# A change to a kernel

A Trainium2 kernel in Tile for eight cores. Each change is traced through the code before it is run; then its result is given, and at the end why.

## The inputs

From the reference program:

~~~python
D_MODEL = 2048
BATCH = 1
SEQ = 256
DEPTH = 1
N_MIXERS = 2
EPS = 1e-6
ML_HEADS = 8
ML_DQK = 128
ML_DV = 256
ML_CHUNK = 64
GATE_CAP = 15.0
SW_HEADS = 32
SW_KV_HEADS = 4
SW_HEAD_DIM = 64
SW_WINDOW = 128
SW_BLOCK = 128
D_FF = 5632
CONV_WIDTH = 3
kernel_name = "hybrid_mlstm_swa_convffn_adaln"
_drawn_inputs = setup_float32
def setup_float32(seed: int = 0) -> dict:
    key = jax.random.key(0)
    ks = jax.random.split(key, 24)
    D, F = D_MODEL, D_FF
    H = ML_HEADS
    ml_in = 2 * H * ML_DQK + 2 * H * ML_DV + 2 * H
    sw_in = (SW_HEADS + 2 * SW_KV_HEADS) * SW_HEAD_DIM
    def nrm(k, shape, scale):
        return jax.random.normal(k, shape, jnp.float32) * scale
    f_bias = jnp.linspace(3.0, 6.0, H, dtype=jnp.float32)
    gate_bias = jnp.concatenate([nrm(ks[4], (H,), 0.1), f_bias + nrm(ks[5], (H,), 0.1)])
    return {
        "x": nrm(ks[0], (BATCH, SEQ, D), 1.0),
        "c": nrm(ks[1], (BATCH, D), 1.0),
        "l0_w_mod": nrm(ks[2], (D, 6 * D), 0.5 * D ** -0.5),
        "l0_b_mod": nrm(ks[3], (6 * D,), 0.01),
        "l0_w_in": nrm(ks[6], (D, ml_in), D ** -0.5),
        "l0_gate_bias": gate_bias,
        "l0_h_norm": 1.0 + nrm(ks[7], (H * ML_DV,), 0.02),
        "l0_w_out": nrm(ks[8], (H * ML_DV, D), (H * ML_DV) ** -0.5),
        "l0_w_up": nrm(ks[9], (D, 2 * F), D ** -0.5),
        "l0_conv_w": nrm(ks[10], (CONV_WIDTH, 2 * F), CONV_WIDTH ** -0.5),
        "l0_conv_b": nrm(ks[11], (2 * F,), 0.01),
        "l0_w_down": nrm(ks[12], (F, D), F ** -0.5),
        "l1_w_mod": nrm(ks[13], (D, 6 * D), 0.5 * D ** -0.5),
        "l1_b_mod": nrm(ks[14], (6 * D,), 0.01),
        "l1_w_qkv": nrm(ks[15], (D, sw_in), D ** -0.5),
        "l1_q_norm": 1.0 + nrm(ks[16], (SW_HEAD_DIM,), 0.02),
        "l1_k_norm": 1.0 + nrm(ks[17], (SW_HEAD_DIM,), 0.02),
        "l1_sinks": nrm(ks[18], (SW_HEADS,), 1.0),
        "l1_w_out": nrm(ks[19], (SW_HEADS * SW_HEAD_DIM, D), (SW_HEADS * SW_HEAD_DIM) ** -0.5),
        "l1_w_up": nrm(ks[20], (D, 2 * F), D ** -0.5),
        "l1_conv_w": nrm(ks[21], (CONV_WIDTH, 2 * F), CONV_WIDTH ** -0.5),
        "l1_conv_b": nrm(ks[22], (2 * F,), 0.01),
        "l1_w_down": nrm(ks[23], (F, D), F ** -0.5),
    }
def setup_float32(seed=0):
    import zlib
    import numpy as np
    out = dict(_drawn_inputs(seed))
    spreads = {}
    factors = {'l0_b_mod': 4.938, 'l0_h_norm': 78.974, 'l0_conv_b': 87.613}
    for name, (base, spread) in spreads.items():
        noise = np.random.default_rng([zlib.crc32(name.encode()), seed]).standard_normal(out[name].shape)
        drawn = base * np.exp(spread * noise) if base else spread * noise
        out[name] = __import__('jax').numpy.asarray(drawn.astype(out[name].dtype))
    for name, factor in factors.items():
        out[name] = (out[name] * factor).astype(out[name].dtype)
    return out
def setup_inputs():
    return {k: jnp.asarray(v).astype(jnp.bfloat16) for k, v in setup_float32(0).items()}
~~~

## The kernel

This version passes the check below.

~~~python
import concourse.bass as bass
import concourse.tile as tile
from concourse import mybir
from concourse.libnrt import PhysicalAddress, get_dma_mask_from_physical, logical_to_physical_core_id
from concourse.masks import make_identity
BF = mybir.dt.bfloat16
F32 = mybir.dt.float32
ACT = mybir.ActivationFunctionType
ALU = mybir.AluOpType
D = 2048
S = 256
NH = 8
DK = 128
DV = 256
FF = 5632
FC = FF // 8
KT = D // 128
EPS = 1e-6
CAP = 15.0
GROUPS = [list(range(8))]
def input_shard_spec():
    return {}
def kernel(tc, ins, outs):
    nc = tc.nc
    with nc.allow_non_contiguous_dma(reason="per-core column slices"), nc.allow_low_precision(
        reason="bf16 operands"
    ):
        _body(tc, nc, ins, outs[0])
def _body(tc, nc, ins, out):
    x_d = ins["x"]
    w_mod = ins["l0_w_mod"]
    w_in = ins["l0_w_in"]
    w_out = ins["l0_w_out"]
    w_up = ins["l0_w_up"]
    w_down = ins["l0_w_down"]
    pe, act, dve, pool, sp = nc.tensor, nc.scalar, nc.vector, nc.gpsimd, nc.sync
    ET = mybir.EngineType
    with (
        tc.sbuf_pool(name="per", bufs=1) as per,
        tc.sbuf_pool(name="wk", bufs=2) as wk,
        tc.sbuf_pool(name="wmp", bufs=3) as wmp,
        tc.psum_pool(name="pm", bufs=5) as pm,
        tc.psum_pool(name="pt", bufs=3) as pt,
        tc.manual_schedule(engines={ET.PE, ET.Activation, ET.DVE, ET.Pool, ET.SP}),
    ):
        def P(shape, dt, name):
            return per.tile(shape, dt, name=name)
        ev0 = P([128, 8, 20], F32, "ev0")
        ev1 = [P([128, 8, 2, 128], BF, f"ev1_{h}") for h in range(2)]
        U = 129
        NU = 2 * U + 2
        ev2 = P([128, 2, 8, NU], BF, "ev2")
        PIECES = [(0, 0, 256), (1, 0, 128), (1, 128, 128)]
        ev3 = [P([128, 8, n], BF, f"ev3_{i}") for i, (_, _, n) in enumerate(PIECES)]
        ev4 = [P([128, 8, 256], BF, f"ev4_{t}") for t in range(2)]
        qkx = P([128, 3, S], BF, "qkx")
        shared = [ev0, qkx, *ev1, ev2, *ev3, *ev4]
        history = []
        last = [4]
        held = []
        def load(dst, src, depth=4):
            depth = last[0] = max(depth, last[0] - 1)
            i = sp.dma_start(out=dst, in_=src)
            while held:
                tc.add_manual_dep(i.ins, held.pop(), mybir.DependencyInfo(
                    mybir.DependencyClass.Sync, mybir.DependencyReason.DATA), reason="let an exchange go first")
            if len(history) >= depth:
                tc.add_manual_dep(i.ins, history[-depth], mybir.DependencyInfo(
                    mybir.DependencyClass.Sync, mybir.DependencyReason.DATA), reason="bounded load queue")
            history.append(i.ins.name)
        c16 = P([16, 128], BF, "c16")
        act.dma_start(out=c16[:], in_=ins["c"][0, :].rearrange("(k p) -> k p", p=128))
        xr = per.tile([128, 2, D], BF, name="xr", tag="big8")
        def load_x(t):
            for h in range(2):
                load(xr[:, t, h * 1024:(h + 1) * 1024], x_d[0, t * 128:(t + 1) * 128, h * 1024:(h + 1) * 1024])
        load_x(0)
        load_x(1)
        pid = nc.partition_id(engines=[ET.SP, ET.Pool, ET.DVE])
        act.preload_act_table_set("natural_log_exp_and_others")
        wmod_v = w_mod.rearrange("(k p) (s n) -> p k s n", p=128, s=6)
        def load_mod_part(w, seg, k, end, step):
            while k < end:
                n = KT - k if KT - k == 4 else step
                load(w[:, k:k + n, :], wmod_v[:, k:k + n, seg, bass.ds(pid * 256, 256)])
                k += n
        def load_mod(seg, step=4, end=KT):
            w = wmp.tile([128, KT, 256], BF, name=f"wm{seg}", tag="wm")
            load_mod_part(w, seg, 0, end, step)
            return w
        wsc1 = load_mod(1)
        wsh1 = load_mod(0)
        idb = P([128, 128], BF, "idb")
        make_identity(nc, idb[:])
        st = P([14, 128], BF, "st")
        pool.dma_start(out=st[0:12, :], in_=ins["l0_b_mod"].rearrange("(s n) -> s n", s=6)[:, bass.ds(pid * 256, 256)]
                       .rearrange("s (j p) -> s j p", p=128))
        pool.dma_start(out=st[12:14, :], in_=ins["l0_h_norm"][bass.ds(pid * 256, 256)].rearrange("(j p) -> j p", p=128))
        gb = P([128, 2], BF, "gb")
        pool.dma_start(out=gb[:], in_=ins["l0_gate_bias"].rearrange("(a h) -> a h", h=8)[:, bass.ds(pid, 1)]
                       .rearrange("a h -> (a h)").partition_broadcast(128))
        win_v = w_in.rearrange("(k p) n -> p k n", p=128)
        mine0 = P([128, 20], F32, "mine0")
        pool.dma_start(out=mine0[:, 4:20].bitcast(BF).rearrange("p (k n) -> p k n", k=2),
                       in_=win_v[:, bass.ds(pid * 2, 2), 6144:6160])
        xs = P([128, 2, 256], BF, "xs")
        for t in range(2):
            pool.tensor_copy(xs[:, t, :], xr[:, t, bass.ds(pid * 256, 256)])
        epst = P([128, 1], F32, "epst")
        dve.memset(epst[:], EPS)
        idf = P([128, 128], F32, "idf")
        make_identity(nc, idf[:])
        maskT = P([128, 128], BF, "maskT")
        dve.memset(maskT[:], 0.0)
        pool.affine_select(out=maskT[:], in_=maskT[:], compare_op=ALU.is_ge, fill=-30000.0,
                           base=0, pattern=[[1, 128]], channel_multiplier=-1)
        tri = P([128, 128], BF, "tri")
        dve.memset(tri[:], 1.0)
        pool.affine_select(out=tri[:], in_=tri[:], compare_op=ALU.is_ge, fill=0.0,
                           base=0, pattern=[[1, 128]], channel_multiplier=-1)
        zer = P([128, 512], BF, "zer")
        dve.memset(zer[:], 0.0)
        win = per.tile([128, KT * 784], BF, name="win", tag="win")
        wqk = win[:, KT * 16:KT * 272].rearrange("p (k n) -> p k n", k=KT)
        wv = win[:, KT * 272:KT * 528].rearrange("p (k n) -> p k n", k=KT)
        wo = win[:, KT * 528:KT * 784].rearrange("p (k n) -> p k n", k=KT)
        qk0 = (pid // 2) * 256 + (pid % 2) * 1024
        def load_qk(k0, k1):
            for k in range(k0, k1, 2):
                load(wqk[:, k:k + 2, :], win_v[:, k:k + 2, bass.ds(qk0, 256)], 7)
        load_qk(0, 10)
        wout = P([128, KT, 256], BF, "wout")
        wu = P([128, 2, KT, 512], BF, "wu")
        wuc = P([128, 2, KT, 256], BF, "wuc")
        wup_v = w_up.rearrange("(k p) (a n) -> p k a n", p=128, a=2)
        def load_up(c, a, chunks):
            for k, n in chunks:
                dst = wu[:, a, k:k + n, c * 256:(c + 1) * 256] if c < 2 else wuc[:, a, k:k + n, :]
                load(dst, wup_v[:, k:k + n, a, bass.ds(pid * FC + min(c * 256, FC - 256), 256)])
        wd = per.tile([128, 6, D], BF, name="wd", tag="win")
        def load_rest():
            for c in range(3):
                for a in range(2):
                    if c or a:
                        load_up(c, a, [(k, 4) for k in range(0, KT, 4)])
            for k in range(5):
                for h in range(2):
                    w = D // 2
                    load(wd[:, k, h * w:(h + 1) * w], w_down[bass.ds(pid * FC + k * 128, 128), h * w:(h + 1) * w])
            for lo in (0, 64):
                load(wd[lo:lo + 64, 5, :], w_down[bass.ds(pid * FC + 640, 64), :])
            return load_mod(5)
        v1 = P([128, 2, 256], BF, "v1")
        aT = P([128, 6, S], BF, "aT")
        onesb = P([128, 1], BF, "onesb")
        onesbb = P([128, 128], BF, "onesbb")
        negf = P([1, 128], BF, "negf")
        with tc.collective(replica_groups=GROUPS, shared_outs=[b[:] for b in shared], sems=14) as cc:
            sems = list(cc.sems)
            def exchange(dst, src, pattern, rearrange=False):
                sem = sems.pop(0)
                kw = dict(rearrange=pattern) if rearrange else dict(repeat=pattern)
                cc.remote_dma_broadcast_einops(dst, src, remote_sem=sem, **kw)
                cc.wait_inc(sem, 16, acquire=[dst])
            def point_to_point(target, dst, src, engines):
                sem = sems.pop(0)
                for arm in tc.SwitchCoreId([ET.Pool], n=512):
                    rank = arm.logical % 8
                    to = logical_to_physical_core_id(arm.logical - rank + target(rank), arm.node_id_4, trn_type="TRN2")
                    mask, n = 0, 0
                    for e in range(16):
                        if n < engines and get_dma_mask_from_physical(arm.pa.phys, to) >> e & 1:
                            mask, n = mask | 1 << e, n + 1
                    assert n == engines
                    pa = PhysicalAddress.from_phys(to, node_id=arm.node_id_4)
                    cc.remote_dma(dst(rank), src(rank), remote_sem=sem, pid=pa.pnc, routing_id=pa.rid, dma_engine_mask=mask)
                return sem
            pc = pt.tile([128, 16], BF, name="pc", tag="t")
            pe.transpose(pc[:], c16[:], idb[0:16, 0:16])
            ce = wk.tile([128, 16], F32, name="ce")
            act.activation(ce[:], pc[:], ACT.Exp, scale=-1.0)
            dve.tensor_scalar(ce[:], ce[:], 1.0, None, ALU.add)
            dve.reciprocal(ce[:], ce[:])
            sc = P([128, 16], BF, "sc")
            scf = P([128, 16], F32, "scf")
            dve.tensor_tensor(scf[:], ce[:], pc[:], ALU.mult)
            dve.tensor_copy(sc[:], scf[:])
            dve.memset(onesb[:], 1.0)
            dve.memset(onesbb[:], 1.0)
            dve.memset(negf[:], -1.0)
            xnT = P([128, KT, S], BF, "xnT")
            def warm(n):
                pw = pt.tile([128, 512], F32, name="pw", tag="t")
                for _ in range(n):
                    pe.matmul(pw[:], idb[:], zer[:], start=True, stop=True)
            def gemv_start(w):
                ps = [pt.tile([128, 1], F32, name="pg", tag="t") for _ in range(2)]
                for g in range(4):
                    gemv_part(ps, w, g)
                return ps
            def gemv_part(ps, w, g):
                for j in range(2):
                    for k in range(4 * g, 4 * g + 4):
                        pe.matmul(ps[j][:], w[:, k, j * 128:(j + 1) * 128], sc[:, k:k + 1], start=k == 0, stop=k == KT - 1)
            def gemv_end(ps, dst, seg):
                for j in range(2):
                    b = cols[:, seg * 2 + j:seg * 2 + j + 1]
                    if j:
                        act.activation(dst[:, j:j + 1], ps[j][:], ACT.Identity, bias=b)
                    else:
                        i = dve.tensor_scalar(dst[:, j:j + 1], ps[j][:], b, None, ALU.add)
                return i.ins.name
            def gemv(w, dst, seg, psum=pt):
                ps = psum.tile([128, 2], F32, name="pg", tag="t" if psum is pt else "m")
                for j in range(2):
                    for k in range(KT):
                        pe.matmul(ps[:, j:j + 1], w[:, k, j * 128:(j + 1) * 128], sc[:, k:k + 1], start=k == 0, stop=k == KT - 1)
                return dve.tensor_tensor(dst, ps[:], cols[:, seg * 2:seg * 2 + 2], ALU.add).ins.name
            def squares(t):
                ss = wk.tile([128, 2], F32, name="ss")
                for h in range(2):
                    junk = xnT[:, 12:16, :].rearrange("p k t -> p (k t)")
                    act.activation(junk, xr[:, t, h * 1024:(h + 1) * 1024], ACT.Square, accum_out=ss[:, h:h + 1])
                return ss
            def root(ss):
                s1 = wk.tile([128, 1], F32, name="s1")
                dve.tensor_tensor(s1[:], ss[:, 0:1], ss[:, 1:2], ALU.add)
                act.activation(s1[:], s1[:], ACT.Ln, scale=1.0 / D, bias=epst[:])
                act.activation(s1[:], s1[:], ACT.Exp, scale=-0.5)
                return s1
            def normalise(t, h, s1):
                dve.tensor_scalar(xr[:, t, h * 512:(h + 1) * 512], xr[:, t, h * 512:(h + 1) * 512], s1[:], None, ALU.mult)
            def trans(t, k):
                px = pt.tile([128, 4, 128], BF, name="px", tag="t")
                for i in range(4):
                    pe.transpose(px[:, i, :], xr[:, t, (k + i) * 128:(k + i + 1) * 128], idb[:])
                return px
            def evac_x(t, g, px, eng=dve):
                dst = xnT[:, 4 * g:4 * g + 4, t * 128:(t + 1) * 128]
                if eng is act:
                    act.activation(dst, px[:], ACT.Copy)
                else:
                    dve.tensor_copy(dst, px[:])
            cols = P([128, 14], F32, "cols")
            pst = pt.tile([128, 14], BF, name="pst", tag="t")
            warm(6)
            pe.transpose(pst[:], st[:], idb[0:14, 0:14])
            s1 = root(squares(0))
            dve.tensor_copy(cols[:], pst[:])
            dve.tensor_scalar(cols[:, 2:4], cols[:, 2:4], 1.0, None, ALU.add)
            dve.tensor_scalar(cols[:, 8:10], cols[:, 8:10], 1.0, None, ALU.add)
            ss1 = squares(1)
            for g in range(4):
                normalise(0, g, s1)
            pxs0 = []
            for g in range(4):
                pxs0.append(trans(0, 4 * g))
                if g == 2:
                    s1 = root(ss1)
                if g > 0:
                    evac_x(0, g - 1, pxs0[g - 1])
            for g in range(4):
                normalise(1, g, s1)
                if g == 0:
                    evac_x(0, 3, pxs0[3])
            pg0 = gemv_start(wsc1)
            pg1 = [pm.tile([128, 1], F32, name="pg", tag="m") for _ in range(2)]
            for g in range(3):
                evac_x(1, g, trans(1, 4 * g), act if g == 1 else dve)
                if g == 0:
                    gemv_end(pg0, mine0[:, 2:4], 1)
                gemv_part(pg1, wsh1, g)
            gemv_part(pg1, wsh1, 3)
            last_mod = gemv_end(pg1, mine0[:, 0:2], 0)
            evac_x(1, 3, trans(1, 12))
            warm(3)
            exchange(ev0[:], mine0[:], "R p f -> S p R f")
            held.append(last_mod)
            load_qk(10, KT)
            for k in range(0, KT, 4):
                load(wv[:, k:k + 4, :], win_v[:, k:k + 4, bass.ds(2048 + pid * 256, 256)])
            for k in range(0, KT, 4):
                load(wo[:, k:k + 4, :], win_v[:, k:k + 4, bass.ds(4096 + pid * 256, 256)])
            wout_v = w_out.rearrange("(k p) n -> p k n", p=128)
            for k, n in ((0, 3), (3, 3), (6, 3), (9, 3), (12, 4)):
                load(wout[:, k:k + n, :], wout_v[:, k:k + n, bass.ds(pid * 256, 256)], 5)
            wmg1 = load_mod(2)
            wsc2 = load_mod(4, 3, 12)
            ccol = P([44, 128], BF, "ccol")
            pool.memset(ccol[:], 0.0)
            for j in range(4):
                src = (ins["l0_conv_w"][j] if j < 3 else ins["l0_conv_b"]).rearrange("(a f) -> a f", a=2)
                r0 = j * 11
                pool.dma_start(out=ccol[r0:r0 + 10, :], in_=src[:, bass.ds(pid * FC, 640)].rearrange("a (t p) -> a t p", p=128))
                pool.dma_start(out=ccol[r0 + 10:r0 + 11, :], in_=src[:, bass.ds(pid * FC + 640, 64)])
            hmT = xnT
            def modulate(eng, dst, src, k):
                r, j = k // 2, k % 2
                if eng is act:
                    act.activation(dst, src, ACT.Identity, scale=ev0[:, r, 2 + j:3 + j], bias=ev0[:, r, j:j + 1])
                else:
                    eng.tensor_scalar(dst, src, ev0[:, r, 2 + j:3 + j], ev0[:, r, j:j + 1], ALU.mult, ALU.add)
            pgt = [pt.tile([128, 16], F32, name=f"pgt{t}", tag="t") for t in range(2)]
            pq = [pm.tile([128, S], F32, name=f"pq{a}", tag="m") for a in range(2)]
            for k in range(KT):
                modulate(act if k % 3 == 2 else dve, hmT[:, k, :], xnT[:, k, :], k)
                for t in range(2):
                    pe.matmul(pgt[t][:], hmT[:, k, t * 128:(t + 1) * 128], ev0[:, k // 2, 4 + k % 2 * 8:12 + k % 2 * 8].bitcast(BF), start=k == 0, stop=k == KT - 1)
                for a in range(2):
                    pe.matmul(pq[a][:], wqk[:, k, a * 128:(a + 1) * 128], hmT[:, k, :], start=k == 0, stop=k == KT - 1)
            gq = P([128, 2, 2], F32, "gq")
            for t in range(2):
                dve.tensor_tensor(gq[:, t, :], pgt[t][:].rearrange("p (a h) -> p a h", a=2)[:, :, bass.ds(pid, 1)]
                                  .rearrange("p a h -> p (a h)"), gb[:], ALU.add)
            act.activation(qkx[:, 0, :], pq[0][:], ACT.Copy, scale=DK ** -0.25)
            dve.tensor_scalar(qkx[:, 2, :], pq[1][:], DK ** -0.25, None, ALU.mult)
            swap = point_to_point(lambda rank: rank ^ 1, lambda rank: qkx[:, 1, :], lambda rank: qkx[:, 2 - 2 * (rank & 1), :], 16)
            cc.wait_inc(swap, 16, acquire=[qkx[:, 1, :]])
            pv = [pm.tile([128, 256], F32, name=f"pv{t}", tag="m") for t in range(2)]
            def v_proj(u0, u1):
                for k in range(2 * u0, 2 * u1):
                    for t in range(2):
                        pe.matmul(pv[t][:], hmT[:, k, t * 128:(t + 1) * 128], wv[:, k, :], start=k == 0, stop=k == KT - 1)
            v_proj(0, 4)
            gf = gq[:].rearrange("p t c -> p (t c)")
            ge = P([128, 4], F32, "ge")
            act.activation(ge[:], gf, ACT.Exp, scale=-2.0 / CAP)
            dve.tensor_scalar(ge[:], ge[:], 1.0, None, ALU.add)
            dve.reciprocal(ge[:], ge[:])
            gc = P([128, 2, 2], F32, "gc")
            dve.tensor_scalar(gc[:].rearrange("p t c -> p (t c)"), ge[:], 2 * CAP, -CAP, ALU.mult, ALU.add)
            ef = P([128, 2], F32, "ef")
            act.activation(ef[:], gc[:, :, 1], ACT.Exp, scale=-1.0)
            nlf = P([128, 2], F32, "nlf")
            act.activation(nlf[:], ef[:], ACT.Ln, bias=1.0)
            pcs = pt.tile([128, 2], F32, name="pcs", tag="t")
            nlp = P([128, 2, 2], BF, "nlp")
            dve.tensor_copy(nlp[:, 0, :], nlf[:])
            dve.tensor_tensor(nlp[:, 1, :], nlf[:], nlp[:, 0, :], ALU.subtract)
            for i in range(2):
                pe.matmul(pcs[:], tri[:], nlp[:, i, :], start=i == 0, stop=False)
            for i in range(2):
                pe.matmul(pcs[:, 1:2], onesbb[:], nlp[:, i, 0:1], start=False, stop=i == 1)
            acol = P([128, 2], F32, "acol")
            dve.tensor_tensor(acol[:], pcs[:], gc[:, :, 0], ALU.add)
            nF = P([128, 2], F32, "nF")
            dve.tensor_copy(nF[:], pcs[:])
            v_proj(4, 6)
            qT = P([128, S], BF, "qT")
            kT = P([128, S], BF, "kT")
            dve.tensor_copy(qT[:], qkx[:, bass.ds(pid % 2, 1), :].rearrange("p a t -> p (a t)"))
            dve.tensor_copy(kT[:], qkx[:, bass.ds(pid % 2 + 1, 1), :].rearrange("p a t -> p (a t)"))
            psc = pm.tile([128, 3, 128], F32, name="psc", tag="m")
            TS = ((0, 0), (1, 0), (1, 1))
            par = pt.tile([1, 256], F32, name="par", tag="t")
            for t in range(2):
                pe.transpose(par[:, t * 128:(t + 1) * 128], acol[:, t:t + 1], idf[:])
            mrow = P([1, 256], BF, "mrow")
            dve.tensor_tensor_scan(out=mrow[:], data0=zer[0:1, 0:256], data1=par[:], initial=0.0, op0=ALU.max, op1=ALU.max)
            v_proj(6, 7)
            for i, (t, s) in enumerate(TS):
                pe.matmul(psc[:, i, :], kT[:, s * 128:(s + 1) * 128], qT[:, t * 128:(t + 1) * 128], start=True, stop=True)
            v_proj(7, 8)
            for t in range(2):
                act.activation(v1[:, t, :], pv[t][:], ACT.Copy)
            dms = {}
            for t, s in TS:
                pdm = pt.tile([128, 128], F32, name="pdm", tag="t")
                if s == t:
                    pe.matmul(pdm[:], idb[:], maskT[:], start=True, stop=False)
                pe.matmul(pdm[:], negf[:], mrow[:, t * 128:(t + 1) * 128], start=s != t, stop=True)
                dm = P([128, 128], F32, f"dm{t}{s}")
                act.activation(dm[:], pdm[:], ACT.Exp, bias=acol[:, s:s + 1])
                dms[t, s] = dm
            po = [pm.tile([128, 2, 128], F32, name="po", tag="m")]
            def o_proj(t, u0, u1):
                for u in range(u0, u1):
                    j, k = u // KT, u % KT
                    pe.matmul(po[t][:, j, :], wo[:, k, j * 128:(j + 1) * 128], hmT[:, k, t * 128:(t + 1) * 128],
                              start=k == 0, stop=k == KT - 1)
            o_proj(0, 0, 8)
            pcl = pt.tile([128, 2, 2], BF, name="pcl", tag="t")
            for t in range(2):
                pe.transpose(pcl[:, t, 0:1], mrow[:, t * 128:(t + 1) * 128], idb[0:1, 0:1])
            ptl = {}
            for i, (t, s) in enumerate(TS):
                w = P([128, 128], BF, f"ptl{t}{s}")
                dve.tensor_tensor(w[:], dms[t, s][:], psc[:, i, :], ALU.mult)
                ptl[t, s] = w
            em = P([128, 2], F32, "em")
            dve.tensor_tensor(em[:], nF[:], pcl[:, :, 0], ALU.subtract)
            act.activation(em[:], em[:], ACT.Exp)
            o_proj(0, 8, 16)
            pn = [pm.tile([128, 256], F32, name=f"pn{t}", tag="m") for t in range(2)]
            pden = pt.tile([128, 2], F32, name="pden", tag="t")
            ssq = P([128, 2], F32, "ssq")
            for t in range(2):
                for s in range(t + 1):
                    pe.matmul(pden[:, t:t + 1], ptl[t, s][:], onesb[:], start=s == 0, stop=s == t)
            for t in range(2):
                for s in range(t + 1):
                    pe.matmul(pn[t][:], ptl[t, s][:], v1[:, s, :], start=s == 0, stop=s == t)
            o_proj(0, 16, 32)
            rd = P([128, 2], F32, "rd")
            dve.scalar_tensor_tensor(rd[:], pden[:], -1.0, em[:], ALU.mult, ALU.max)
            dve.tensor_tensor(rd[:], rd[:], pden[:], ALU.max)
            dve.scalar_tensor_tensor(rd[:], rd[:], EPS, rd[:], ALU.mult, ALU.mult)
            msq = P([128, 2], F32, "msq")
            def head_norm(t):
                jk = wk.tile([128, 256], BF, name="jk")
                act.activation(jk[:], pn[t][:], ACT.Square, accum_out=ssq[:, t:t + 1])
                act.activation(msq[:, t:t + 1], ssq[:, t:t + 1], ACT.Ln, scale=1.0 / DV, bias=rd[:, t:t + 1])
                act.activation(msq[:, t:t + 1], msq[:, t:t + 1], ACT.Exp, scale=-0.5)
                og = wk.tile([128, 256], BF, name="og")
                dve.tensor_scalar(og[:], pn[t][:], msq[:, t:t + 1], None, ALU.mult)
                return og
            last_turn = []
            def turn(og):
                pog = pt.tile([128, 2, 128], BF, name="pog", tag="t")
                for j in range(2):
                    pe.transpose(pog[:, j, :], og[:, j * 128:(j + 1) * 128], idb[:])
                w = wk.tile([128, 2, 128], BF, name="ogT")
                for j in range(2):
                    i = dve.tensor_scalar(w[:, j, :], pog[:, j, :], cols[:, 12 + j:13 + j], None, ALU.mult)
                last_turn.append(i.ins.name)
                return w
            def gate(t):
                eo = wk.tile([128, 2, 128], F32, name="eo")
                act.activation(eo[:], po[t][:], ACT.Exp, scale=-1.0)
                act.activation(eo[:], eo[:], ACT.Ln, bias=1.0)
                sg = wk.tile([128, 2, 128], BF, name="sgo")
                act.activation(sg[:], eo[:], ACT.Exp, scale=-1.0)
                return sg
            def send_o(t, ogT, sg):
                o1 = P([128, 2, 128], BF, f"o1_{t}")
                i = dve.tensor_tensor(o1[:], ogT[:], sg[:], ALU.mult)
                exchange(ev1[t][:], o1[:], "R p j f -> S p R j f")
                return i.ins.name
            xsT = P([128, 2, S], BF, "xsT")
            pxs = pt.tile([128, 2, S], BF, name="pxs", tag="t")
            for j in range(2):
                for t in range(2):
                    pe.transpose(pxs[:, j, t * 128:(t + 1) * 128], xs[:, t, j * 128:(j + 1) * 128], idb[:])
            po.append(pm.tile([128, 2, 128], F32, name="po", tag="m"))
            og0 = head_norm(0)
            sg0 = gate(0)
            o_proj(1, 0, 6)
            ogT0 = turn(og0)
            send_o(0, ogT0, sg0)
            held.append(last_turn[0])
            load_mod_part(wsc2, 4, 12, KT, 4)
            dve.tensor_copy(xsT[:], pxs[:])
            og1 = head_norm(1)
            g1 = P([128, 2], F32, "g1")
            sc2 = P([128, 2], F32, "sc2")
            o_proj(1, 6, 32)
            gemv(wmg1, g1[:], 2)
            ogT1 = turn(og1)
            sg1 = gate(1)
            held.append(send_o(1, ogT1, sg1))
            wsh2 = load_mod(3, 4, 8)
            ccols = P([128, 44], F32, "ccols")
            pcc = pt.tile([128, 44], BF, name="pcc", tag="t")
            pe.transpose(pcc[:], ccol[:], idb[0:44, 0:44])
            dve.tensor_copy(ccols[:], pcc[:])
            wsum = P([128, 11], F32, "wsum")
            dve.tensor_tensor(wsum[:], ccols[:, 0:11], ccols[:, 11:22], ALU.add)
            dve.tensor_tensor(wsum[:], wsum[:], ccols[:, 22:33], ALU.add)
            warm(1)
            def cw(tap, ft):
                return ccols[:, tap * 11 + ft:tap * 11 + ft + 1]
            x1T = [P([128, 2, 128], F32, f"x1T{t}") for t in range(2)]
            hf = [P([128, NU], BF, f"hf{t}") for t in range(2)]
            dve.memset(hf[0][:, 0:2 * U].rearrange("p (j n) -> p j n", j=2)[:, :, 128], 0.0)
            x1 = [P([128, 256], F32, f"x1_{t}") for t in range(2)]
            py = []
            def w_out_proj(t, j, k0=0, k1=KT):
                if j == 0 and k0 == 0:
                    py.append([pm.tile([128, 128], F32, name="py", tag="m") for _ in range(2)])
                for k in range(k0, k1):
                    pe.matmul(py[t][j][:], wout[:, k, j * 128:(j + 1) * 128], ev1[t][:, k // 2, k % 2, :],
                              start=k == 0, stop=k == KT - 1)
            def residual_sum(t):
                sq = wk.tile([128, 2, 128], BF, name="sq")
                prs = pt.tile([128, 1], F32, name="prs", tag="t")
                for j in range(2):
                    dve.scalar_tensor_tensor(x1T[t][:, j, :], py[t][j][:], g1[:, j:j + 1],
                                             xsT[:, j, t * 128:(t + 1) * 128], ALU.mult, ALU.add)
                    act.activation(sq[:, j, :], x1T[t][:, j, :], ACT.Square)
                sqs[t] = (sq, prs)
            sqs = {}
            def scale_hf(t):
                dve.tensor_scalar(hf[t][:, 0:128], x1T[t][:, 0, :], sc2[:, 0:1], None, ALU.mult)
                act.activation(hf[t][:, U:U + 128], x1T[t][:, 1, :], ACT.Copy, scale=sc2[:, 1:2])
            def squares_sum(t):
                sq, prs = sqs[t]
                for j in range(2):
                    pe.matmul(prs[:], sq[:, j, :], onesb[:], start=j == 0, stop=j == 1)
                return dve.tensor_copy(hf[t][:, 2 * U:2 * U + 2].bitcast(F32), prs[:]).ins.name
            def send_hf(t, after):
                held.append(after)
                exchange(ev2[:, t].bitcast(F32), hf[t][:].bitcast(F32), "R p f -> S p R f")
            def residual(t):
                pxx = pt.tile([128, 256], F32, name="pxx", tag="t")
                for j in range(2):
                    pe.transpose(pxx[:, j * 128:(j + 1) * 128], x1T[t][:, j, :], idf[:])
                act.activation(x1[t][:], pxx[:], ACT.Copy)
            rb = P([128, S], F32, "rb")
            def rstd():
                tot = wk.tile([128, 2], F32, name="tot")
                dve.reduce_sum(tot[:], ev2[:, :, :, 2 * U:2 * U + 2].bitcast(F32), axis=mybir.AxisListType.XY)
                act.activation(tot[:], tot[:], ACT.Ln, scale=1.0 / D, bias=epst[:])
                act.activation(tot[:], tot[:], ACT.Exp, scale=-0.5)
                dg = wk.tile([128, 2, S], BF, name="dg", bufs=1)
                for t in range(2):
                    c = slice(t * 128, (t + 1) * 128)
                    dve.tensor_scalar(dg[:, 0, c], idf[:], tot[:, t:t + 1], None, ALU.mult)
                    dve.scalar_tensor_tensor(dg[:, 1, c], idf[:], tot[:, t:t + 1], dg[:, 0, c], ALU.mult, ALU.subtract)
                return dg
            def spread(dg):
                prb = pt.tile([128, S], F32, name="prb", tag="t")
                for i in range(2):
                    pe.matmul(prb[:], onesbb[:], dg[:, i, :], start=i == 0, stop=i == 1)
                act.activation(rb[:], prb[:], ACT.Copy)
            w_out_proj(0, 0)
            w_out_proj(0, 1)
            residual_sum(0)
            gemv(wsc2, sc2[:], 4)
            scale_hf(0)
            send_hf(0, squares_sum(0))
            load_mod_part(wsh2, 3, 8, KT, 4)
            load_up(0, 0, [(0, 4), (4, 4), (8, 4)])
            w_out_proj(1, 0)
            w_out_proj(1, 1)
            residual_sum(1)
            scale_hf(1)
            residual(0)
            squares_sum(1)
            residual(1)
            warm(4)
            send_hf(1, gemv_end(gemv_start(wsh2), hf[1][:, 0:258].rearrange("p (j n) -> p j n", j=2)[:, :, 128], 3))
            load_up(0, 0, [(12, 4)])
            wmg2 = load_rest()
            wux = P([128, KT, 2, 64], BF, "wux")
            zz = [P([128, 2 + S], BF, f"zz{ft}") for ft in range(11)]
            bs = P([128, 11], F32, "bs")
            pus = {}
            gates = {}
            acs = {}
            def weights(ft, k):
                if ft == 10:
                    return wux[:, k].rearrange("p a n -> p (a n)")
                a, i = ft // 5, ft % 5
                return wu[:, a, k, i * 128:(i + 1) * 128] if i < 4 else wuc[:, a, k, 64:192]
            def mm_up(ft, k):
                pe.matmul(pus[ft][:], weights(ft, k), ev2[:, :, k // 2, (k % 2) * U:(k % 2) * U + U],
                          start=k == 0, stop=k == KT - 1)
            def mm_up_half(ft, t, k):
                pe.matmul(halves[ft][t][:], weights(ft, k), ev2[:, t, k // 2, (k % 2) * U:(k % 2) * U + U],
                          start=k == 0, stop=k == KT - 1)
            def new_up(ft, pool=pm):
                pus[ft] = pool.tile([128, 2, U], F32, name="pu", tag="m" if pool is pm else "t")
            halves = {}
            def evac(ft):
                z = zz[ft]
                if ft in halves:
                    for t in range(2):
                        dve.tensor_tensor(z[:, 2 + t * 128:130 + t * 128], halves[ft][t][:, 0:128],
                                          rb[:, t * 128:(t + 1) * 128], ALU.mult)
                    sh = halves[ft][1][:, 128:129]
                else:
                    dve.tensor_tensor(z[:, 2:258].rearrange("p (t n) -> p t n", t=2), pus[ft][:, :, 0:128],
                                      rb[:].rearrange("p (t n) -> p t n", t=2), ALU.mult)
                    sh = pus[ft][:, 1, 128:129]
                ac = wk.tile([128, S], F32, name="ac", bufs=4)
                acs[ft] = ac
                act.activation(bs[:, ft:ft + 1], sh, ACT.Identity, scale=wsum[:, ft:ft + 1], bias=cw(3, ft))
                act.activation(z[:, 0:2], sh.to_broadcast([128, 2]), ACT.Copy, scale=-1.0)
                act.activation(ac[:], z[:, 2:258], ACT.Identity, scale=cw(2, ft), bias=bs[:, ft:ft + 1])
            def tap(ft, i):
                z, ac = zz[ft], acs[ft]
                dve.scalar_tensor_tensor(ac[:], z[:, i:i + S], cw(i, ft), ac[:], ALU.mult, ALU.add)
            def gate_of(ft):
                r = slice(64, 128) if ft == 10 else slice(0, 128)
                sg = P([128, S], BF, f"sg{ft}")
                act.activation(sg[r, :], acs[ft][0:r.stop - r.start, :], ACT.Silu)
                gates[ft] = sg
            def product(ft):
                ac = acs[ft]
                if ft < 10:
                    dve.tensor_tensor(aT[:, ft - 5, :], gates[ft - 5][:], ac[:], ALU.mult)
                else:
                    for lo in (0, 64):
                        dve.tensor_tensor(aT[lo:lo + 64, 5, :], gates[10][64:128, :], ac[64:128, :], ALU.mult)
            convs = []
            products = []
            def finish_conv(between=lambda: None):
                ft = convs.pop(0) if convs else None
                if ft is not None:
                    tap(ft, 1)
                between()
                if ft is not None:
                    tap(ft, 0)
                    if ft < 5 or ft == 10:
                        gate_of(ft)
                while products:
                    product(products.pop(0))
                if ft is not None and ft >= 5:
                    products.append(ft)
            g2 = P([128, 2], F32, "g2")
            g2p = P([128, 2, 2], BF, "g2p")
            g2b = P([128, 256], F32, "g2b")
            def g2_gemv():
                gemv(wmg2, g2[:], 5, pm)
                dve.tensor_copy(g2p[:, 0, :], g2[:])
                dve.tensor_tensor(g2p[:, 1, :], g2[:], g2p[:, 0, :], ALU.subtract)
            def g2_spread():
                pgb = pm.tile([128, 256], F32, name="pgb", tag="m")
                for j in range(2):
                    for i in range(2):
                        pe.matmul(pgb[:, j * 128:(j + 1) * 128], g2p[:, i, j:j + 1].to_broadcast([128, 128]), idb[:],
                                  start=i == 0, stop=i == 1)
                dve.tensor_copy(g2b[:], pgb[:])
            def extra(eng, a, k0, k1):
                for k in range(k0, k1, 4):
                    eng.tensor_copy(wux[:, k:k + 4, a], wuc[:, a, k:k + 4, 192:256])
            for ft in (0, 1):
                halves[ft] = [pm.tile([128, U], F32, name="pu", tag="m") for _ in range(2)]
            for t, k0, k1 in ((0, 0, 12), (1, 0, 12), (0, 12, 16), (1, 12, 16)):
                if (t, k0) == (0, 12):
                    dg = rstd()
                    act.preload_act_table_set("silu_and_others")
                for k in range(k0, k1):
                    for ft in (0, 1):
                        mm_up_half(ft, t, k)
            for ft in (5, 6):
                new_up(ft, pt)
            for k in range(KT):
                for ft in (5, 6):
                    mm_up(ft, k)
                if k == 1:
                    spread(dg)
            for ft in (0, 1):
                evac(ft)
                convs.append(ft)
            finish_conv()
            finish_conv()
            for ft in (5, 6):
                evac(ft)
                convs.append(ft)
            finish_conv()
            for ft in (2, 3, 7, 8, 4, 9, 10):
                if ft == 4:
                    extra(pool, 0, 0, 16)
                if ft == 9:
                    extra(dve, 1, 0, 16)
                new_up(ft)
                for k in range(KT):
                    mm_up(ft, k)
                finish_conv(lambda: evac(ft))
                convs.append(ft)
            while convs or products:
                finish_conv()
            part_ = per.tile([128, 2 * D], BF, name="part", tag="big8")
            part, o = [], 0
            for _, _, n in PIECES:
                part.append(part_[:, o:o + 8 * n].rearrange("p (s c) -> p s c", s=8))
                o += 8 * n
            def down_bank(t, b, ks, pd, slots=slice(0, 8)):
                for k in ks:
                    r = slice(0, 128) if k < 5 else slice(64 * (b % 2), 64 * (b % 2) + 64)
                    rhs = wd[r, k, :].rearrange("p (s c) -> p s c", s=8)[:, slots, b * 64:(b + 1) * 64]
                    pe.matmul(pd[:].rearrange("p (s c) -> p s c", c=64)[:, slots, :],
                              aT[r, k, t * 128:(t + 1) * 128], rhs,
                              start=k == (5 if t else 0), stop=k == (4 if t else 5))
            def down_out(t, b, pd, eng, slots=slice(0, 8)):
                i = 0 if t == 0 else 1 + b // 2
                dst = part[i][:, slots, b * 64 - PIECES[i][1]:b * 64 - PIECES[i][1] + 64]
                src = pd[:].rearrange("p (s c) -> p s c", c=64)[:, slots, :]
                if eng is act:
                    act.activation(dst, src, ACT.Copy)
                else:
                    dve.tensor_copy(dst, src)
            def send_part(i):
                exchange(ev3[i][:], part[i], "R p S f -> S p R f", rearrange=True)
            def final_sum(i):
                n = PIECES[i][2]
                if i < 2:
                    f = wk.tile([128, n], F32, name="f0", bufs=1)
                    dve.reduce_sum(f[:], ev3[i][:].rearrange("p r f -> p f r"), axis=mybir.AxisListType.X)
                else:
                    f = pt.tile([128, n], F32, name="pf", tag="t")
                    for r in range(8):
                        pe.matmul(f[:], idb[:], ev3[i][:, r, :], start=r == 0, stop=r == 7)
                return f
            fin = [P([128, 256], BF, f"fin{t}") for t in range(2)]
            def final_part(i, f):
                t, c, n = PIECES[i]
                f1 = wk.tile([128, 256], F32, name="f1")
                dve.tensor_tensor(f1[:, 0:n], f[:], g2b[:, c:c + n], ALU.mult)
                return dve.tensor_tensor(fin[t][:, c:c + n], f1[:, 0:n], x1[t][:, c:c + n], ALU.add).ins.name
            banks = [pm.tile([128, 512], F32, name="pd", tag="m") for _ in range(5)]
            banks += [pt.tile([128, 512], F32, name="pd", tag="t") for _ in range(3)]
            for k in range(5):
                for b in range(4):
                    down_bank(0, b, [k], banks[b])
            for t in range(2):
                for b in range(4):
                    down_bank(t, b, [5], banks[4 * t + b])
            for b in range(4):
                down_out(0, b, banks[b], act if b % 2 else dve)
            send_part(0)
            def store(t, r0, r1):
                return sp.dma_start(out=out[0, t * 128 + r0:t * 128 + r1, :], in_=ev4[t][r0:r1].rearrange("p r f -> p (r f)"))
            g2_gemv()
            for b in range(4):
                down_bank(1, b, range(5), banks[4 + b])
                down_out(1, b, banks[4 + b], act)
                if b == 0:
                    g2_spread()
                if b == 1:
                    send_part(1)
                    final_part(0, final_sum(0))
                if b == 2:
                    exchange(ev4[0][:], fin[0][:], "R p f -> S p R f")
                if b == 3:
                    send_part(2)
            with tc.If(pid == 0):
                store(0, 0, 64)
            final_part(1, final_sum(1))
            arrivals = []
            def send_out(c, n):
                sem = point_to_point(lambda rank: 0, lambda rank: ev4[1][:, rank, c:c + n],
                                     lambda rank: fin[1][:, c:c + n], 8)
                arrivals.append((sem, ev4[1][:, :, c:c + n]))
            send_out(0, 128)
            done = final_part(2, final_sum(2))
            send_out(128, 128)
            with tc.If(pid == 0):
                tc.add_manual_dep(store(0, 64, 128).ins, done, mybir.DependencyInfo(
                    mybir.DependencyClass.Sync, mybir.DependencyReason.DATA), reason="let the last exchange go first")
                for sem, dst in arrivals:
                    cc.wait_inc(sem, 64, acquire=[dst])
                store(1, 0, 128)
~~~

## The check

Each version is built for the chip and then run in the instruction-level simulator with its race detector on. The run must end, and the outputs must be finite and agree with the reference within bounds. A version can fail by a data race, a semaphore race, a deadlock, NaN or inf, wrong values, a read of memory that it has not written, or a refusal by the build. The simulator fills memory that was never written with NaN and refuses most reads of bytes that still belong to an earlier tile. Tile gives a tile its slot at its first write; tiles of one tag take their slots in the order in which the code first writes them, while other ready work may be reordered; a deadlock over slots is found when the kernel is built.

## Change 1, to the kernel above

~~~diff
--- before.py
+++ after.py
@@ -147,8 +147,8 @@
                 for h in range(2):
                     w = D // 2
                     load(wd[:, k, h * w:(h + 1) * w], w_down[bass.ds(pid * FC + k * 128, 128), h * w:(h + 1) * w])
-            for lo in (0, 64):
-                load(wd[lo:lo + 64, 5, :], w_down[bass.ds(pid * FC + 640, 64), :])
+            for h in range(2):
+                load(wd[64 * h:64 * h + 64, 5, 0:1024], w_down[bass.ds(pid * FC + 640, 64), h * 1024:(h + 1) * 1024])
             return load_mod(5)
         v1 = P([128, 2, 256], BF, "v1")
         aT = P([128, 6, S], BF, "aT")
@@ -620,7 +620,7 @@
                     for i in range(2):
                         pe.matmul(pgb[:, j * 128:(j + 1) * 128], g2p[:, i, j:j + 1].to_broadcast([128, 128]), idb[:],
                                   start=i == 0, stop=i == 1)
-                dve.tensor_copy(g2b[:], pgb[:])
+                act.activation(g2b[:], pgb[:], ACT.Copy)
             def extra(eng, a, k0, k1):
                 for k in range(k0, k1, 4):
                     eng.tensor_copy(wux[:, k:k + 4, a], wuc[:, a, k:k + 4, 192:256])
@@ -666,13 +666,17 @@
             for _, _, n in PIECES:
                 part.append(part_[:, o:o + 8 * n].rearrange("p (s c) -> p s c", s=8))
                 o += 8 * n
-            def down_bank(t, b, ks, pd, slots=slice(0, 8)):
-                for k in ks:
-                    r = slice(0, 128) if k < 5 else slice(64 * (b % 2), 64 * (b % 2) + 64)
-                    rhs = wd[r, k, :].rearrange("p (s c) -> p s c", s=8)[:, slots, b * 64:(b + 1) * 64]
-                    pe.matmul(pd[:].rearrange("p (s c) -> p s c", c=64)[:, slots, :],
-                              aT[r, k, t * 128:(t + 1) * 128], rhs,
-                              start=k == (5 if t else 0), stop=k == (4 if t else 5))
+            def down_mm(t, b, k, pd, slots=slice(0, 8), rows=slice(0, 128), start=False, stop=False):
+                n = 8 if k < 5 else 4
+                rhs = wd[rows, k, 0:n * 256].rearrange("p (s c) -> p s c", s=n)[:, :, b * 64:(b + 1) * 64]
+                pe.matmul(pd[:].rearrange("p (s c) -> p s c", c=64)[:, slots, :],
+                          aT[rows, k, t * 128:(t + 1) * 128], rhs, start=start, stop=stop)
+            def down_pair(t, b, banks, start, stop):
+                for i in range(2):
+                    for h in range(2):
+                        c = b + (h + i) % 2
+                        down_mm(t, c, 5, banks[c], slice(4 * h, 4 * h + 4), slice(64 * h, 64 * h + 64),
+                                start=start and i == 0, stop=stop and i == 1)
             def down_out(t, b, pd, eng, slots=slice(0, 8)):
                 i = 0 if t == 0 else 1 + b // 2
                 dst = part[i][:, slots, b * 64 - PIECES[i][1]:b * 64 - PIECES[i][1] + 64]
@@ -703,21 +707,23 @@
             banks += [pt.tile([128, 512], F32, name="pd", tag="t") for _ in range(3)]
             for k in range(5):
                 for b in range(4):
-                    down_bank(0, b, [k], banks[b])
+                    down_mm(0, b, k, banks[b], start=k == 0)
             for t in range(2):
-                for b in range(4):
-                    down_bank(t, b, [5], banks[4 * t + b])
+                for b in (0, 2):
+                    down_pair(t, b, banks[4 * t:], start=t == 1, stop=t == 0)
             for b in range(4):
                 down_out(0, b, banks[b], act if b % 2 else dve)
             send_part(0)
             def store(t, r0, r1):
                 return sp.dma_start(out=out[0, t * 128 + r0:t * 128 + r1, :], in_=ev4[t][r0:r1].rearrange("p r f -> p (r f)"))
-            g2_gemv()
             for b in range(4):
-                down_bank(1, b, range(5), banks[4 + b])
+                for k in range(5):
+                    down_mm(1, b, k, banks[4 + b], stop=k == 4)
+                    if (b, k) == (1, 3):
+                        g2_spread()
                 down_out(1, b, banks[4 + b], act)
                 if b == 0:
-                    g2_spread()
+                    g2_gemv()
                 if b == 1:
                     send_part(1)
                     final_part(0, final_sum(0))
~~~

### Trace

1. The diff, hunk by hunk.
   - `load_rest`: the last two `wd` loads now bring 64 rows by 1024 columns each, with different columns in the upper and lower partitions.
   - `g2_spread`: the evacuation of `pgb` into `g2b` moves from DVE to ACT.
   - `down_bank` becomes `down_mm` and `down_pair`. The k = 5 contraction is split by column half and row half, into the tiles `banks[0..7]`.
   - Final phase: t = 0 starts at k = 0. `down_pair` closes t = 0 and opens t = 1. `g2_gemv` moves behind bank 4 and `g2_spread` between k = 3 and k = 4 of b = 1. Both use tag "m" of `pm`.

2. Is every byte of `wd[:, 5, :]` that is read also written? The loads are `wd[0:64, 5, 0:1024]` from columns 0..1023 and `wd[64:128, 5, 0:1024]` from columns 1024..2047. `down_mm` with k = 5 takes n = 4, so `rhs = wd[rows, 5, 0:1024]`, viewed as 4 slots of 256. Columns 1024..2047 of k = 5 stay unwritten, and no line reads them. For k < 5, n = 8 reads 2048 columns, all loaded in two halves.

3. Do values match slots? For h = 1, rows 64..127 hold weight columns 1024..2047, which are slots 4..7, and the output is `slots=slice(4, 8)`. For h = 0 the slots are 0..3. Output shape is [128, 4, 64] and rhs is [64, 4, 64]. The contraction partner `aT[rows, 5, ...]` is the same 64 features in both halves, because `product(10)` writes `aT[lo:lo + 64, 5, :]` for lo = 0 and 64. Each bank c receives h = 0 and h = 1 once: for b = 0, i = 0 gives (h0, bank 0), (h1, bank 1); i = 1 gives (h0, bank 1), (h1, bank 0). Coverage is complete and the arithmetic is right.

4. Do the written bits come out right? For t = 0, k = 0 has `start=True` over all 512 columns, and k = 1..4 and the pair add. For t = 1, bank 4 first gets (h0, slots 0..3, start). That clears the whole bank's bits and sets columns 0..255. Its second write, (h1, slots 4..7, no start), finds clear bits and overwrites. Bank 5 first gets (h1, slots 4..7, start), then (h0, slots 0..3, no start), which overwrites likewise. k = 0..4 then add over 512 set columns. The Trainium skill's PSUM page states both behaviours: a start clears the whole 2 KiB bank, and a later write onto clear bits overwrites. No stale value is added. The missing stop on one half has no effect on data.

5. Are the matmuls into one bank ordered? For b = 0, t = 0 the PE issue order is:
   - M1: rows 0..63 into bank 0, columns 0..255.
   - M2: rows 64..127 into bank 1, columns 256..511.
   - M3: rows 0..63 into bank 1, columns 0..255.
   - M4: rows 64..127 into bank 0, columns 256..511.

   M1 and M2 use different row tiles and different banks, so their concurrency is harmless. M2 and M3 also use different row tiles, rows 64..127 against rows 0..63, but both write bank 1 on all 128 partitions.

6. Can M2 and M3 be in flight together? M3 shares its rows with M1, so it queues behind M1. M2 starts, by the Trainium skill's TensorE page, about 4 ns after M1 when row groups differ, and runs the same 256 columns. When M1 stops streaming and M3 may begin, M2 is still at its tail. Start and end follow program order, but that is not exclusion: M3 may start before M2 ends. M4 against M1 on bank 0 has M2 and M3 between, yet M4 only needs rows 64..127 free, that is M2's end, a few nanoseconds behind M1's.

7. Does anything separate them? Both are PE instructions on one tile, and Tile gives two TensorE instructions queue order only, which is enough except across row tiles. No `add_manual_dep` or semaphore wait stands in `down_pair`. The Trainium skill's PSUM page says different row tiles cannot access one bank at the same time, that software must synchronise them, and that disjoint columns do not help. Such a pair raised `PSUM_COLLISION` when measured.

8. Did the old code have this? `r = slice(64 * (b % 2), ...)` gave bank b one row half only: bank 0 rows 0..63, bank 1 rows 64..127, banks 2 and 3 alike. Its neighbours in the same bank were k < 5 matmuls on rows 0..127, which overlap either half's rows. So no bank took two disjoint row tiles. Elsewhere, `pdm` mixes K = 128 with K = 1 at row 0, which share rows. The change is the first to put two disjoint row tiles into one bank. It does so in every call: four calls, for t = 0, 1 and b = 0, 2.

9. Does the moved `g2` work deadlock over slots? `pm` has 5 slots: banks 0..4. `pg` and then `pgb` come after them. `down_out(0, b)` frees banks 0..3, so both find slots without waiting for bank 4. In PE order, bank 4's k = 0..4, then the `g2_gemv` matmuls, then bank 5's k = 0..3, then the spread, then k = 4. DVE's `g2p` copies wait only for the gemv. No cycle appears.

10. Is the ACT copy legal and in time? It reads fp32 PSUM and writes fp32 SBUF, and Copy is filler in every table set. ACT order is `down_out(1, 0)`, the `g2b` copy, `down_out(1, 1)`; the copy waits only for the spread's matmuls, which precede bank 5's last one. `final_part(0)` follows at the end of b == 1, after `g2b` is written, and Tile adds the ACT-to-DVE wait. `g2p` is written in the b == 0 pass, before the spread at (1, 3). Space does not grow.

11. Load queue: the two shortened loads keep their count and order, so the `history` chain is unchanged, and `wd` still takes its slot at its first write.

12. Weighing. Data, bits, slots and the moved gate work hold. The remaining fault is step 5's: M2 and M3 write one bank from disjoint row tiles with only queue order between them. Whether the simulator reports it depends on how it models concurrent row tiles, which no printed line shows. The forecast is a PSUM bank conflict between the half-row matmuls of `down_pair`; if that goes unreported, the values should agree.

Verdict before the run: it fails with a data race (chance of passing: 33 in 100).

### Result

The version failed with a data race.

~~~text
concourse.bass_interp.WorkerRaceCondition: Worker process crashed during simulation: 1 (exit code 1), 2 (exit code 1), 3 (exit code 1), 4 (exit code 1), 5 (exit code 1), 6 (exit code 1), 7 (exit code 1), 8 (exit code 1)
Worker 1 raised bass_rust.PsumBankConflict: PSUM bank conflict (core 0): PE WRITE(pd_1873) and the earlier PE WRITE(pd_1873) both use PSUM bank 3, partitions 0-31, and nothing orders them: the earlier instruction is PE instruction #1400 and engine PE is only synchronized with PE instructions through #1356. PSUM collision: two Tensor Engine matmuls from different row tiles (stationary operands at SBUF partitions 64 and 0, tiling mode 64x128) write the same PSUM bank quadrant (partitions 0-127 and 0-127) without ordering. The PE array runs different row tiles of one tiling mode concurrently; on  [cut]
Prior Instruction I-1901 :  PE Matmult wait:S[DMAHW2_88]>=176 out=[dt.float32@pd_1873_set+256:[[512, 128], [1, 256]]] in=[dt.bfloat16@wd_185_set+796736:[[12288, 64], [256, 4], [1, 64]], dt.bfloat16@aT_187_set+99584:[[1536, 64], [1, 128]]] start_tensor_calc=False stop_tensor_calc=False tile_size=(64, 128) tile_position=(64, 0) ldweights=False  layer=timed_kernel
Current Instruction I-1902 :  PE Matmult out=[dt.float32@pd_1873_set:[[512, 128], [1, 256]]] in=[dt.bfloat16@wd_185_set+10304:[[12288, 64], [256, 4], [1, 64]], dt.bfloat16@aT_187_set+1280:[[1536, 64], [1, 128]]] start_tensor_calc=False stop_tensor_calc=True tile_size=(64, 128) tile_position=(0, 0) ldweights=False  update:S[PE_88]+=23 layer=timed_kernel
Prior Instruction Traceback:
File "kernel.py", line 28, in kernel
_body(tc, nc, ins, outs[0])
File "kernel.py", line 713, in _body
down_pair(t, b, banks[4 * t:], start=t == 1, stop=t == 0)
File "kernel.py", line 678, in down_pair
down_mm(t, c, 5, b
~~~

## Trying a fix

Step 5 found it: I-1901 is M2 (rows 64, `pd_1873` columns from 256), I-1902 is M3 (row 0). Their offsets give t = 0, c = 1. One cure is to let each bank draw all its slots from one row half; regrouping banks as 4 slots by 128 columns supplies that.

~~~diff
--- before.py
+++ after.py
@@ -667,19 +667,18 @@
                 part.append(part_[:, o:o + 8 * n].rearrange("p (s c) -> p s c", s=8))
                 o += 8 * n
-            def down_mm(t, b, k, pd, slots=slice(0, 8), rows=slice(0, 128), start=False, stop=False):
-                n = 8 if k < 5 else 4
-                rhs = wd[rows, k, 0:n * 256].rearrange("p (s c) -> p s c", s=n)[:, :, b * 64:(b + 1) * 64]
-                pe.matmul(pd[:].rearrange("p (s c) -> p s c", c=64)[:, slots, :],
-                          aT[rows, k, t * 128:(t + 1) * 128], rhs, start=start, stop=stop)
-            def down_pair(t, b, banks, start, stop):
-                for i in range(2):
-                    for h in range(2):
-                        c = b + (h + i) % 2
-                        down_mm(t, c, 5, banks[c], slice(4 * h, 4 * h + 4), slice(64 * h, 64 * h + 64),
-                                start=start and i == 0, stop=stop and i == 1)
-            def down_out(t, b, pd, eng, slots=slice(0, 8)):
-                i = 0 if t == 0 else 1 + b // 2
-                dst = part[i][:, slots, b * 64 - PIECES[i][1]:b * 64 - PIECES[i][1] + 64]
-                src = pd[:].rearrange("p (s c) -> p s c", c=64)[:, slots, :]
+            def down_mm(t, b, k, pd):
+                q, h = b // 2, b % 2
+                rows = slice(0, 128) if k < 5 else slice(64 * h, 64 * h + 64)
+                lo = h * 1024 if k < 5 else 0
+                rhs = wd[rows, k, lo:lo + 1024].rearrange("p (s c) -> p s c", s=4)[:, :, q * 128:(q + 1) * 128]
+                pe.matmul(pd[:].rearrange("p (s c) -> p s c", c=128),
+                          aT[rows, k, t * 128:(t + 1) * 128], rhs,
+                          start=k == (5 if t else 0), stop=k == (4 if t else 5))
+            def down_out(t, b, pd, eng):
+                q, h = b // 2, b % 2
+                i = 0 if t == 0 else 1 + q
+                c0 = q * 128 - PIECES[i][1]
+                dst = part[i][:, 4 * h:4 * h + 4, c0:c0 + 128]
+                src = pd[:].rearrange("p (s c) -> p s c", c=128)
                 if eng is act:
                     act.activation(dst, src, ACT.Copy)
@@ -708,8 +707,8 @@
             for k in range(5):
                 for b in range(4):
-                    down_mm(0, b, k, banks[b], start=k == 0)
+                    down_mm(0, b, k, banks[b])
             for t in range(2):
-                for b in (0, 2):
-                    down_pair(t, b, banks[4 * t:], start=t == 1, stop=t == 0)
+                for b in range(4):
+                    down_mm(t, b, 5, banks[4 * t + b])
             for b in range(4):
                 down_out(0, b, banks[b], act if b % 2 else dve)
@@ -719,5 +718,5 @@
             for b in range(4):
                 for k in range(5):
-                    down_mm(1, b, k, banks[4 + b], stop=k == 4)
+                    down_mm(1, b, k, banks[4 + b])
                     if (b, k) == (1, 3):
                         g2_spread()
~~~

Bank b now takes slots of half h = b % 2 and columns of q = b // 2, so k = 5 writes all 512 columns from one row half. Banks 0 and 1 of t = 1 still complete the 128-column piece sent at b == 1, banks 2 and 3 the next. The halved loads remain. The new risk is an indexing slip in `down_out`; a hidden fault in the moved g2 work is the other. Both look small. Chance of passing: 90 in 100.

The patched version passed the check.

The patched version passed; it was not run on a chip. The patch cures the fault: each bank now has one row half at k = 5, and every other matmul into it uses all rows. It adds no wait. It keeps the halved loads, the moved g2 work and the ACT copy, and gives up only the split of a bank by row half, with `down_pair`. No run tested those kept hunks alone.

## Why change 1 failed

The PSUM page that step 7 cites decides the case: different row tiles may not write one bank at the same time, and software must order them; disjoint columns do not help. Before the change, `64 * (b % 2)` gave each bank one row half, and its k < 5 matmuls use all rows.

A chip would be harmed: the same page reports error 1004 from such pairs at four or more fp32 columns.

The trace in hindsight. The forecast was right. Steps 5 and 7 decided it, and both hold: the pair of half-row writes in one bank, and the missing order between them. Step 12 left open whether the simulator models concurrent row tiles; the message settles that it does. The trace named no second fault, and none showed. The failing run stopped at a t = 0 pair, before the t = 1 writes of step 4 and the ACT copy of step 10; a slot deadlock as in step 9 would have been found at the build, which went through. The patched version leaves the moved `g2_gemv` and `g2_spread` and the ACT copy as change 1 has them, so its pass supports steps 9 and 10. It does not test step 4's overwriting second write, because k = 5 at t = 1 now covers all 512 columns of a bank in one matmul.

To carry over. When a change splits a contraction over partition halves, list for each PSUM bank the row tiles that write it; two disjoint ones that write the same 32-partition quadrant of a bank must not run at once, even on different columns and in one TensorE queue: they need an order between them, such as a completion wait, or the outputs regrouped so that each bank takes one row half.
